# A change to a kernel

A Trainium2 kernel in raw Bass for eight cores. Each change is traced through the code before it is run; then its result is given, and at the end why.

## The inputs

From the reference program:

~~~python
D_MODEL = 1024
BATCH = 1
SEQ = 2048
DEPTH = 1
N_MIXERS = 2
ATTN_HEADS = 16
ATTN_KV_HEADS = 2
ATTN_HEAD_DIM = 64
WINDOW = 128
BLOCK = 128
ATTN_QKV_WIDTH = (ATTN_HEADS + 2 * ATTN_KV_HEADS) * ATTN_HEAD_DIM
MLSTM_HEADS = 8
MLSTM_QK_DIM = 64
MLSTM_V_DIM = 128
CHUNK = 64
MLSTM_IN_WIDTH = MLSTM_HEADS * (2 * MLSTM_QK_DIM + 2 * MLSTM_V_DIM) + 2 * MLSTM_HEADS
D_FF = 2816
CONV_WIDTH = 3
PLE_DIM = 256
LN_EPS = 1e-5
ALPHA = (2.0 * DEPTH) ** 0.25
BETA = (8.0 * DEPTH) ** -0.25
kernel_name = "hybrid_swa_sink_mlstm_convffn_deepnorm"
N_ATTN_LAYERS = _n_layers_of(0)
N_MLSTM_LAYERS = _n_layers_of(1)
_drawn_inputs = setup_inputs
def setup_inputs(seed: int = 0) -> dict:
    key = jax.random.key(seed)
    ks = jax.random.split(key, 24)
    nrm = lambda k, shape: jax.random.normal(k, shape, jnp.float32)
    NA, NM = N_ATTN_LAYERS, N_MLSTM_LAYERS
    f_bias = jnp.broadcast_to(jnp.linspace(3.0, 6.0, MLSTM_HEADS, dtype=jnp.float32), (NM, MLSTM_HEADS))
    mlstm_b_gates = jnp.concatenate(
        [0.1 * nrm(ks[8], (NM, MLSTM_HEADS)), f_bias + 0.1 * nrm(ks[9], (NM, MLSTM_HEADS))], axis=-1)
    return {
        "x": nrm(ks[0], (BATCH, SEQ, D_MODEL)),
        "p": nrm(ks[1], (DEPTH, BATCH, SEQ, PLE_DIM)),
        "attn_w_qkv": nrm(ks[2], (NA, D_MODEL, ATTN_QKV_WIDTH)) * D_MODEL ** -0.5,
        "attn_b_qkv": 0.02 * nrm(ks[3], (NA, ATTN_QKV_WIDTH)),
        "attn_sinks": 0.5 * nrm(ks[4], (NA, ATTN_HEADS)),
        "attn_w_o": nrm(ks[5], (NA, ATTN_HEADS * ATTN_HEAD_DIM, D_MODEL)) * (ATTN_HEADS * ATTN_HEAD_DIM) ** -0.5 * BETA,
        "mlstm_w_in": nrm(ks[6], (NM, D_MODEL, MLSTM_IN_WIDTH)) * D_MODEL ** -0.5,
        "mlstm_b_gates": mlstm_b_gates,
        "mlstm_w_out": nrm(ks[7], (NM, MLSTM_HEADS * MLSTM_V_DIM, D_MODEL)) * (MLSTM_HEADS * MLSTM_V_DIM) ** -0.5 * BETA,
        "ln1_g": 1.0 + 0.02 * nrm(ks[10], (DEPTH, D_MODEL)),
        "ln1_b": 0.02 * nrm(ks[11], (DEPTH, D_MODEL)),
        "ffn_w_up": nrm(ks[12], (DEPTH, D_MODEL, 2 * D_FF)) * D_MODEL ** -0.5,
        "ffn_conv_w": nrm(ks[13], (DEPTH, CONV_WIDTH, 2 * D_FF)) * CONV_WIDTH ** -0.5,
        "ffn_conv_b": 0.02 * nrm(ks[14], (DEPTH, 2 * D_FF)),
        "ffn_w_down": nrm(ks[15], (DEPTH, D_FF, D_MODEL)) * D_FF ** -0.5 * BETA,
        "ple_w": nrm(ks[16], (DEPTH, PLE_DIM, D_MODEL)) * PLE_DIM ** -0.5,
        "ple_gate_w": nrm(ks[17], (DEPTH, D_MODEL, D_MODEL)) * D_MODEL ** -0.5,
        "ple_gate_b": 0.02 * nrm(ks[18], (DEPTH, D_MODEL)),
        "ln2_g": 1.0 + 0.02 * nrm(ks[19], (DEPTH, D_MODEL)),
        "ln2_b": 0.02 * nrm(ks[20], (DEPTH, D_MODEL)),
    }
def setup_inputs(seed=0):
    import zlib
    import numpy as np
    out = dict(_drawn_inputs(seed))
    spreads = {}
    factors = {'attn_b_qkv': 5.879,
     'attn_sinks': 5.822,
     'ln1_g': 2.987,
     'ln1_b': 2.894,
     'ffn_conv_b': 6.984,
     'ple_gate_b': 64.0,
     'ln2_g': 8.07,
     'ln2_b': 8.379}
    for name, (base, spread) in spreads.items():
        noise = np.random.default_rng([zlib.crc32(name.encode()), seed]).standard_normal(out[name].shape)
        drawn = base * np.exp(spread * noise) if base else spread * noise
        out[name] = __import__('jax').numpy.asarray(drawn.astype(out[name].dtype))
    for name, factor in factors.items():
        out[name] = (out[name] * factor).astype(out[name].dtype)
    return out
~~~

## The kernel

This version passes the check below. Parts that the changes do not touch are left out, as marked.

~~~python
from contextlib import ExitStack
import numpy as np
import concourse.bass as bass
from concourse import mybir
F32 = mybir.dt.float32
F32R = mybir.dt.float32r
ALU = mybir.AluOpType
ACT = mybir.ActivationFunctionType
P = 128
CORES = 8
SEQ, D = 2048, 1024
HEADS, KV, HD = 16, 2, 64
PAIRS = HEADS // KV
FF, PLE = 2816, 256
WINDOW, CONV = 128, 3
KT = D // P
NF = FF // P
HALF = 512
TOK = SEQ // CORES
TB = TOK // P
HALO = CONV - 1
NQ = HALO + TOK
NK = WINDOW + NQ
HK = HALO + P
HR = HALO * PAIRS
# ... lines 26 to 28 left out
SLOPES = [2.0 ** (-8.0 * (h + 1) / HEADS) for h in range(HEADS)]
ORDER = ([("k", 0), ("q", 0), ("v", 0)] + [("q", j) for j in range(1, PAIRS)] + [("p", 0)]
# ... lines 31 to 33 left out
UNIT = {name: u for u, name in enumerate(ORDER)}
EARLY = 3
# ... lines 36 to 43 left out
C_BK = C_BQ + PAIRS
C_BV = C_BK + 1
C_END = C_BV + 1
T_DIST = 0
T_QS = T_DIST + TB * 2 * P
T_REAL = T_QS + PAIRS
T_END = T_REAL + 1
# ... lines 51 to 55 left out
Z_PARTS = [(0, 4), (4, 6), (6, 7), (7, 8)]
ZN_PARTS = [(0, 1), (1, 4), (4, 7), (7, 8)]
# ... lines 58 to 63 left out
def build(nc, xT, pT_in, w_qkv, w_o, w_ple, w_gate, w_up, w_down, columns, tables, halo_tables, sinks,
# ... lines 65 to 68 left out
    with ExitStack() as ctx:
# ... lines 70 to 79 left out
        def new(name, shape, dt=F32):
            return nc.alloc_sbuf_tensor_at(name, shape, dt, offset=room(size(shape)))
        def share(*tensors):
            place = room(max(sum(size(s) for _, s, _ in ts) for ts in tensors))
            made = []
            for ts in tensors:
                o = place
                for name, shape, dt in ts:
                    made.append(nc.alloc_sbuf_tensor_at(name, shape, dt, offset=o))
                    o += size(shape)
            return made
        raw = [new(f"raw{i}", [P, 1024]) for i in range(RAW)]
        split = [[new(f"w{i}{part}", [P, 1024], F32R) for part in ("h", "l")] for i in range(SPLIT)]
        x_raw = new("x_raw", [P, KT, NK])
        xh, xl, x1h, x1l = share([("xh", [P, KT, NK], F32R), ("xl", [P, KT, NK], F32R)],
                                 [("x1h", [P, KT, NQ], F32R), ("x1l", [P, KT, NQ], F32R)])
        qh, ql, g2_b, b2_b, gelu0, gelu1, acth0, acth1, acth2, actl0, actl1, actl2, tap0, tap1 = share(
            [("qh", [P, PAIRS, NQ], F32R), ("ql", [P, PAIRS, NQ], F32R)],
            [("g2_b", [P, D], F32), ("b2_b", [P, D], F32)] + [(f"gelu{i}", [P, TOK], F32) for i in range(2)]
            + [(f"act{part}{i}", [P, TOK], F32R) for part in "hl" for i in range(ACTS)]
# ... lines 100 to 106 stand in the diff
        ks = [new(f"k{part}", [P, NK], F32R) for part in ("h", "l")]
# ... lines 108 to 114 stand in the diff
        g1_b, b1_b, gate_bb = new("g1_b", [P, D]), new("b1_b", [P, D]), new("gate_bb", [P, D])
        cols, table = new("cols", [P, C_END]), new("table", [P, T_END])
        hal = new("hal", [P, H_END])
# ... lines 118 to 124 stand in the diff
        hsink, hm, hbias, hsmx, hesink, hden, hrden = (
            new(n, [P, KV]) for n in ("hsink", "hm", "hbias", "hsmx", "hesink", "hden", "hrden"))
        hmean, hvar = new("hmean", [P, HALO]), new("hvar", [P, HALO])
        hz, hsq = new("hz", [P, KT, HALO]), new("hsq", [P, KT, HALO])
        mhalf = new("mhalf", [P, HALO])
        stats, mv = new("stats", [P, TB, KT, 6]), new("mv", [P, TB, 2])
        rstd, shift = new("rstd", [P, TB, 1]), new("shift", [P, TB, 1])
        bank = [ctx.enter_context(nc.psum_tensor(f"bank{i}", [P, HALF], F32)) for i in range(8)]
        def sem(name):
            return ctx.enter_context(nc.semaphore(name))
        raw_in = [sem(f"raw_in{i}") for i in range(RAW)]
        early_in = [[sem(f"early_in{u}{i}") for i in range(2)] for u in range(EARLY)]
        early_hi, early_lo = sem("early_hi"), [sem("early_lo0"), sem("early_lo1")]
        x_in = [sem(f"x_in{i}") for i in range(KT)]
        cols_in, table_in, sinks_in, hal_in, p_in = (sem("cols_in"), sem("table_in"), sem("sinks_in"), sem("hal_in"),
                                                 sem("p_in"))
        rows1_in, rows2_in = sem("rows1_in"), sem("rows2_in")
        w_hi, w_lo_gp, w_lo_ve, w_used = sem("w_hi"), sem("w_lo_gp"), sem("w_lo_ve"), sem("w_used")
        const_ok, ident_ok, ones_ok = sem("const_ok"), sem("ident_ok"), sem("ones_ok")
        x_hi, x_lo, p_hi, p_lo = sem("x_hi"), sem("x_lo"), sem("p_hi"), sem("p_lo")
# ... lines 145 to 153 stand in the diff
        ple_ps, ple_ok = sem("ple_ps"), sem("ple_ok")
        z_ok, z_turned, z_read, ln1_ok, zn_ve, zn_act = sem("z_ok"), sem("z_turned"), sem("z_read"), sem("ln1_ok"), sem("zn_ve"), \
            sem("zn_act")
        x1_turned, x1_sum, x1_hi, x1_lo = sem("x1_turned"), sem("x1_sum"), sem("x1_hi"), sem("x1_lo")
        ln1_var, ln1_rstd, ln2_var, ln2_rstd, hz_var, hz_rstd = (sem("ln1_var"), sem("ln1_rstd"), sem("ln2_var"),
                                                                 sem("ln2_rstd"), sem("hz_var"), sem("hz_rstd"))
        hz_ps, hz_sq, hz_sum, hz_hi, hz_lo = sem("hz_ps"), sem("hz_sq"), sem("hz_sum"), sem("hz_hi"), sem("hz_lo")
        gate_ps, gate_sum, gate_sig, resid, rows1_ok = (sem("gate_ps"), sem("gate_sum"), sem("gate_sig"), sem("resid"),
                                                        sem("rows1_ok"))
# ... lines 163 to 169 stand in the diff
        def z_rows(b, n, end=None):
            end = end or n + 1
            if n == KT - 1:
                return bank[B_O[0]][:, b * P:(b + 1) * P]
            return bank[rows_bank(b, n // 4)][:, n % 4 * P:(n % 4 + end - n) * P]
        def q_bank(j):
            return bank[B_Q[(j + 1) % 2]]
        def up_bank(kind, f):
            return bank[f % 2 * 2 + (kind == "uu")]
        def used(kind, i):
            return w_used, UNIT[kind, i] + 1
# ... lines 181 to 184 left out
        def f32(ap):
            return ap.bitcast(F32)
        block = ctx.enter_context(nc.Block())
        @block.sync
        def _(sp):
# ... lines 190 to 197 left out
            def load_early(u, i):
                kind, n = ORDER[u]
                sp.dma_start(raw[u][:, i * HALF:(i + 1) * HALF],
                             weights[kind](n)[:, i * HALF:(i + 1) * HALF]).then_inc(early_in[u][i], 16)
# ... lines 202 to 205 left out
            sp.dma_start(cols[:, :], columns[:, :]).then_inc(cols_in, 16)
            for i in range(2):
                load_early(1, i)
            sp.dma_start(table[:, :], tables[:, :]).then_inc(table_in, 16)
            for i in range(2):
                load_early(2, i)
            sp.dma_start(sink_b[:, :, :].rearrange("p a j -> p (a j)"), sinks[0, :].partition_broadcast(P)).then_inc(sinks_in, 16)
# ... lines 213 to 215 left out
            sp.dma_start(p_raw[:, :, :], pT_in[:, :, :]).then_inc(p_in, 16)
# ... lines 217 to 227 left out
            for b, half, done, count in ((1, 0, y_ve, 1), (1, 1, y_ve, 2), (0, 0, y_gp, 1), (0, 1, y_ve, 3)):
                sp.wait_ge(done, count)
                sp.dma_start(out[b, :, half * HALF:(half + 1) * HALF],
                             y[:, b, half * HALF:(half + 1) * HALF]).then_inc(stored, 16)
            sp.wait_ge(stored, 16 * 2 * TB)
        @block.tensor
        def _(pe):
# ... lines 235 to 238 left out
            def stationary(u, o, x, x_ready=None):
                if u >= EARLY:
                    pe.wait_ge(*low_done(u))
                w = split[u % SPLIT]
                for k in range(KT):
                    if u < EARLY and k % (KT // 2) == 0:
                        pe.wait_ge(early_lo[k * 2 // KT], u + 1)
                    if x_ready == x_lo:
                        pe.wait_ge(x_lo, k + 1)
                    if x_ready == o_lo and k == PAIRS - 1:
                        pe.wait_ge(o_lo, PAIRS)
                    last = mm3(o, [blocks(w[i])[:, k, :] for i in range(2)], [x[i](k) for i in range(2)],
                               k == 0, k == KT - 1)
                last.then_inc(w_used, 1)
            def tokens(x, first, n):
                return [lambda k, i=i: x[i][:, k, first:first + n] for i in range(2)]
            def project_q(j):
                if j == 1:
                    pe.wait_ge(k_lo, 1)
                if j >= 2:
                    pe.wait_ge(q_lo, j - 1)
                stationary(UNIT["q", j], q_bank(j)[:, 0:NQ], tokens(xs, NK - NQ, NQ))
            def scores(j):
                pe.wait_ge(q_lo, j + 1)
                pe.wait_ge(k_lo, 1)
                if j >= 1:
                    pe.wait_ge(logits_ok, TB * j)
                for b in range(TB):
                    for n, (a, e) in enumerate(((0, 0), (0, 1), (1, 0))):
                        for h in range(KV):
                            last = pe.matmul(bank[B_QK[h]][:, b * 2 * P:(b + 1) * 2 * P],
                                             qs[a][h * HD:(h + 1) * HD, j, HALO + b * P:HALO + (b + 1) * P],
                                             ks[e][h * HD:(h + 1) * HD, HALO + b * P:HALO + (b + 2) * P],
                                             start=n == 0, stop=n == 2, skip_group_check=True)
                last.then_inc(qk_ps, 1)
            def turn_v():
# ... lines 275 to 311 stand in the diff
                    for h in range(KV):
                        last = pe.matmul(bank[B_Q[h]][:, 0:HK],
                                         hqs[a][h * HD:(h + 1) * HD, :],
                                         ks[e][h * HD:(h + 1) * HD, 0:HK],
                                         start=n == 0, stop=n == 2, skip_group_check=True)
                last.then_inc(h_qk, 1)
            def halo_turn_prob():
                pe.wait_ge(h_exp, 1)
                for h in range(KV):
                    pe.transpose(bank[B_Q[0]][:, h * HR:(h + 1) * HR], hprob[0:HR, h, HALO:HK], ident[0:HR, 0:HR])
                for h in range(KV):
                    last = pe.transpose(bank[B_Q[0]][0:HALO, (KV + h) * HR:(KV + h + 1) * HR], hprob[0:HR, h, 0:HALO],
                                        ident[0:HR, 0:HR])
                last.then_inc(h_turned, 1)
            def halo_weigh_v():
                pe.wait_ge(h_probT, 1)
                for h in range(KV):
                    s = slice(h * HD, (h + 1) * HD)
                    pe.matmul(bank[B_Q[1]][0:HR, s], hprobT[:, h, :], v[:, 0, s], start=True, stop=False,
                              skip_group_check=True)
# ... lines 332 to 334 left out
            def halo_turn_o():
                pe.wait_ge(h_o, 1)
                pe.transpose(bank[B_Q[0]][:, 0:HR], ho[0:HR, :], ident[0:HR, 0:HR]).then_inc(h_oT, 1)
            def embed(i, b, k):
                u = UNIT["p", i]
                if (b, k) == (0, 0):
                    pe.wait_ge(*low_done(u))
                    pe.wait_ge(p_lo, 1)
                if k == 0 and i == 0:
                    pe.wait_ge(logits_ok, TB * PAIRS)
# ... lines 345 to 354 left out
            def project_o(n):
                if n == 0:
                    pe.wait_ge(h_lo, 1)
                    pe.wait_ge(o_lo, PAIRS - 1)
# ... lines 359 to 381 left out
            def halo_mean(src):
                pe.matmul(bank[B_HALO][:, 0:KT * HALO], ones[:, :], src, start=True, stop=True,
                          skip_group_check=True).then_inc(hz_ps, 1)
# ... lines 385 to 408 left out
            def down(f):
                pe.wait_ge(*low_done(UNIT["d", f]))
# ... lines 411 to 417 left out
            def down_last():
                for b in range(TB):
                    for half in range(2):
                        for f in (NF - 2, NF - 1):
                            if (b, half) == (0, 0):
                                pe.wait_ge(*low_done(UNIT["d", f]))
                                pe.wait_ge(act_lo, f + 1)
                            last = down_part(f, b, half)
                        last.then_inc(down_ps, 1)
            pe.wait_ge(ones_ok, 1)
# ... lines 428 to 459 stand in the diff
                    turn_z(n - 1)
            embed(1, 0, 0)
            turn_z(KT - 1)
            embed(1, 0, 1)
            for k in range(2):
                embed(1, 1, k)
            keep_warm(WARM_LN1)
            turn_x1(0)
            turn_x1(1)
# ... lines 469 to 487 left out
        def _(sc):
            def copy(o, i):
                return sc.activation(o, i, ACT.Copy)
            def high(kind, i):
                u = UNIT[kind, i]
                sc.wait_ge(raw_in[u % RAW], 16 * (u // RAW + (u % RAW >= EARLY)))
                if u >= SPLIT:
                    sc.wait_ge(w_used, u - SPLIT + 1)
                copy(split[u % SPLIT][0][:, :], raw[u % RAW][:, :]).then_inc(w_hi, 1)
            def x_high(k):
                sc.wait_ge(x_in[k], 16)
                copy(xh[:, k, :], x_raw[:, k, :]).then_inc(x_hi, 1)
            def q_high(j):
                sc.wait_ge(q_sum, j + 1)
                copy(qh[:, j, :], q_bank(j)[:, 0:NQ]).then_inc(q_hi, 1)
            def exps(j):
# ... lines 504 to 515 stand in the diff
                    sc.activation(hprob[0:HR, h, :], hprob[0:HR, h, :], ACT.Exp, scale=hal[0:HR, H_SLOPE + h:H_SLOPE + h + 1],
                                  bias=hbias[0:HR, h:h + 1], accum_out=hden[0:HR, h:h + 1])
                sc.activation(hesink[0:HR, :], hsmx[0:HR, :], ACT.Exp).then_inc(h_exp, 1)
            def prob_out(j):
# ... lines 520 to 529 stand in the diff
                else:
                    sc.wait_ge(*used("p", i))
                copy(ple[:, b, i * HALF:(i + 1) * HALF], bank[B_PLE[b]][:, :]).then_inc(ple_ok, 1)
            def high_early(u, i):
                sc.wait_ge(early_in[u][i], 16)
                s = slice(i * HALF, (i + 1) * HALF)
                copy(split[u][0][:, s], raw[u][:, s]).then_inc(early_hi, 1)
            sc.wait_ge(ones_ok, 1)
            sc.activation(hesink[0:HR, :], ones[0:HR, 0:KV], ACT.Exp)
            for k in range(KT):
                x_high(k)
                if k in (0, 3):
                    high_early(0, k // 3)
            high_early(1, 0)
            high_early(1, 1)
            sc.wait_ge(k_sum, 1)
            copy(ks[0][:, :], bank[B_Q[0]][:, 0:NK]).then_inc(k_hi, 1)
            high_early(2, 0)
# ... lines 548 to 583 stand in the diff
                high("o", n)
            high("p", 1)
            for k in range(3):
                high("g", k)
            for b in range(TB):
                ple_out(1, b)
            sc.wait_ge(ln1_ok, 1)
            def normalise_z(part):
                n, end = ZN_PARTS[part]
                if part == len(ZN_PARTS) - 1:
                    sc.wait_ge(zn_ve, part + 1)
                sc.activation(zn[:, 1, n * P:end * P], z_rows(1, n, end), ACT.Identity, scale=rstd[:, 1, :],
                              bias=shift[:, 1, :]).then_inc(zn_act, 1)
            normalise_z(0)
            normalise_z(1)
            for k in range(KT):
                sc.wait_ge(x1_sum, k + 1)
                copy(x1h[:, k, HALO:NQ], bank[B_X1[k % 2]][:, 0:TOK]).then_inc(x1_hi, 1)
# ... lines 602 to 605 left out
                if k == KT - 2:
                    sc.wait_ge(hz_sum, 1)
                    copy(x1h[:, :, 0:HALO], hz[:, :, :]).then_inc(hz_hi, 1)
# ... lines 609 to 617 left out
            def new_tap(kind, a, f, free, done):
# ... lines 619 to 622 left out
                sc.activation(tap[a][:, :], up_bank(kind, f)[:, HALO:NQ], ACT.Identity, scale=cols[:, c + 2:c + 3],
                              bias=cols[:, c + 3:c + 4]).then_inc(done, 1)
            for f in range(NF):
# ... lines 626 to 632 left out
                sc.activation(gelu[f % 2][:, :], up_bank("ug", f)[:, 0:TOK], ACT.Gelu_apprx_tanh).then_inc(gelu_ok, 1)
# ... lines 634 to 638 left out
                copy(acts[f % ACTS][0][:, :], up_bank("uu", f)[:, 0:TOK]).then_inc(act_hi, 1)
# ... lines 640 to 644 left out
            for half in range(2):
                s = slice(half * HALF, (half + 1) * HALF)
                sc.activation(y[:, 0, s], y[:, 0, s], ACT.Identity, scale=rstd[:, 0, :], bias=shift[:, 0, :]).then_inc(y_act, 1)
        @block.vector
        def _(ve):
            def own():
                ve.drain()
            def low(kind, i):
                u = UNIT[kind, i]
                w = split[u % SPLIT]
                ve.wait_ge(w_hi, u + 1 - EARLY)
                ve.tensor_tensor(w[1][:, :], raw[u % RAW][:, :], f32(w[0][:, :]), ALU.subtract).then_inc(w_lo_ve, 1)
            def low_early(u, i):
                s = slice(i * HALF, (i + 1) * HALF)
                ve.wait_ge(early_hi, 2 * u + i + 1)
                ve.tensor_tensor(split[u][1][:, s], raw[u][:, s], f32(split[u][0][:, s]), ALU.subtract).then_inc(early_lo[i], 1)
            def add_q(j):
                ve.wait_ge(*used("q", j))
                ve.tensor_scalar(q_bank(j)[:, 0:NQ], q_bank(j)[:, 0:NQ], table[:, T_QS + j:T_QS + j + 1],
                                 bqs[:, j:j + 1], ALU.mult, ALU.add).then_inc(q_sum, 1)
# ... lines 665 to 708 stand in the diff
                if k == 0:
                    low_early(0, 0)
            low_early(1, 0)
            ve.wait_ge(cols_in, 16)
            ve.wait_ge(*used("k", 0))
            ve.tensor_scalar(bank[B_Q[0]][:, 0:NK], bank[B_Q[0]][:, 0:NK], cols[:, C_BK:C_BK + 1], None,
                             ALU.add).then_inc(k_sum, 1)
            ve.wait_ge(table_in, 16)
            ve.tensor_tensor(bqs[:, :], cols[:, C_BQ:C_BQ + PAIRS], table[:, T_QS:T_QS + PAIRS], ALU.mult)
            ve.wait_ge(k_hi, 1)
            ve.tensor_tensor(ks[1][:, :], bank[B_Q[0]][:, 0:NK], f32(ks[0][:, :]), ALU.subtract).then_inc(k_lo, 1)
            low_early(2, 0)
            own()
            add_q(0)
            low_q(0)
            ve.wait_ge(sinks_in, 16)
            ve.wait_ge(hal_in, 16)
            ve.tensor_scalar(nsink_b[:, :, :], sink_b[:, :, :], -1.0, None, ALU.mult)
# ... lines 727 to 737 stand in the diff
                    ve.wait_ge(h_qk, 1)
                    for h in range(KV):
                        ve.tensor_tensor_reduce(hprob[0:HR, h, :], bank[B_Q[h]][0:HR, 0:HK], hal[0:HR, H_DIST:H_DIST + HK],
                                                1.0, hsink[0:HR, h:h + 1], ALU.add, ALU.max, hm[0:HR, h:h + 1])
                    own()
                    ve.scalar_tensor_tensor(hbias[0:HR, :], hm[0:HR, :], -1.0, hal[0:HR, H_SLOPE:H_SLOPE + KV],
                                            ALU.mult, ALU.mult)
# ... lines 745 to 753 stand in the diff
                    ve.wait_ge(hq_zero, 1)
                    own()
# ... lines 756 to 784 stand in the diff
                for b in range(TB):
                    for n in range(first, end):
                        last = ln_stats(b, n, z_rows(b, n))
                return last
            def ln_var(b, parts):
                return ve.bn_aggr(mv[:, b, :], stats[:, b, 0:parts, :])
            def ln_shift(b):
                return ve.scalar_tensor_tensor(shift[:, b, :], mv[:, b, 0:1], -1.0, rstd[:, b, :], ALU.mult, ALU.mult)
            for n in range(KT):
                if n in (KT - 2, KT - 1):
                    first, end = Z_PARTS[n - KT + 2]
                    ve.wait_ge(z_turned, end)
                    ln1_stats(first, end).then_inc(z_read, 1)
                ve.wait_ge(*used("o", n))
                ve.scalar_tensor_tensor(x_raw[:, n, NK - NQ:NK], x_raw[:, n, NK - NQ:NK], ALPHA, bank[B_O[n % 2]][:, 0:NQ],
                                        ALU.mult, ALU.add).then_inc(z_ok, 1)
                if n % 2 == 0 and n + 3 < KT:
                    low("o", n + 3)
                if n == 1:
                    ve.wait_ge(rows1_in, 16 * 3)
                    ve.tensor_scalar(g1_b[:, :], g1_b[:, :], ALPHA, None, ALU.mult)
                    ve.tensor_scalar(b1_b[:, :], b1_b[:, :], ALPHA, None, ALU.mult).then_inc(rows1_ok, 1)
                if n == 5:
                    low("g", 1)
            for n, end in Z_PARTS[2:]:
                ve.wait_ge(z_turned, end)
# ... lines 811 to 818 left out
            def normalise_z(part):
                n, end = ZN_PARTS[part]
                ve.tensor_scalar(zn[:, 0, n * P:end * P], z_rows(0, n, end), mv[:, 0, 0:1], rstd[:, 0, :],
                                 ALU.subtract, ALU.mult).then_inc(zn_ve, 1)
            normalise_z(0)
            normalise_z(1)
            def add_x1(k):
                ve.wait_ge(x1_turned, k + 1)
                ve.tensor_scalar(bank[B_X1[k % 2]][:, 0:TOK], bank[B_X1[k % 2]][:, 0:TOK], cols[:, C_G1 + k:C_G1 + k + 1],
                                 cols[:, C_B1 + k:C_B1 + k + 1], ALU.mult, ALU.add).then_inc(x1_sum, 1)
# ... lines 829 to 835 left out
            def low_x1(k):
                ve.wait_ge(x1_hi, k + 1)
                ve.tensor_tensor(x1l[:, k, HALO:NQ], bank[B_X1[k % 2]][:, 0:TOK], f32(x1h[:, k, HALO:NQ]),
                                 ALU.subtract).then_inc(x1_lo, 1)
            def halo_ln1(k):
                if k == 1:
# ... lines 842 to 846 left out
                    ve.tensor_tensor(hsq[:, :, :], hz[:, :, :], hz[:, :, :], ALU.mult).then_inc(hz_sq, 1)
# ... lines 848 to 850 left out
                if k == 4:
# ... lines 852 to 858 left out
                    ve.tensor_scalar(hz[:, :, :], hz[:, :, :], table[:, T_REAL:T_REAL + 1], None, ALU.mult).then_inc(hz_sum, 1)
# ... lines 860 to 873 left out
            ve.tensor_tensor(x1l[:, :, 0:HALO], hz[:, :, :], f32(x1h[:, :, 0:HALO]), ALU.subtract).then_inc(hz_lo, 1)
            low("ug", 0)
            for half in range(2):
                s = slice(half * HALF, (half + 1) * HALF)
                for b in range(TB):
# ... lines 879 to 882 left out
                    ve.tensor_tensor(gate[:, b, s], bank[rows_bank(b, half)][:, :], gate_bb[:, s], ALU.add).then_inc(gate_sum, 1)
# ... lines 884 to 899 left out
            for f in range(NF):
# ... lines 901 to 905 left out
                ve.tensor_tensor(conv_u, conv_u, gelu[f % 2][:, :], ALU.mult).then_inc(prod_ok, 1)
# ... lines 907 to 911 left out
                ve.tensor_tensor(acts[f % ACTS][1][:, :], conv_u, f32(acts[f % ACTS][0][:, :]), ALU.subtract).then_inc(act_lo, 1)
# ... lines 913 to 931 left out
            for half in range(2):
                s = slice(half * HALF, (half + 1) * HALF)
                ve.scalar_tensor_tensor(y[:, 1, s], y[:, 1, s], rstd[:, 1, :], b2_b[:, s], ALU.mult, ALU.add).then_inc(y_ve, 1)
# ... lines 935 to 937 left out
            ve.tensor_tensor(y[:, 0, HALF:], y[:, 0, HALF:], b2_b[:, HALF:], ALU.add).then_inc(y_ve, 1)
        @block.gpsimd
        def _(gp):
            gp.memset(ones[:, :], 1.0 / D).then_inc(ones_ok, 1)
            gp.memset(ident[:, :], 0.0).then_inc(const_ok, 1)
# ... lines 943 to 946 left out
            gp.wait_ge(const_ok, 1)
            gp.affine_select(out=ident[:, :], in_=ident[:, :], compare_op=ALU.not_equal, fill=1.0, base=0,
                             pattern=[[-1, P]], channel_multiplier=1).then_inc(ident_ok, 1)
            def lows(first, end):
                for u in range(first, end):
                    if not low_on_vector(u):
                        w = split[u % SPLIT]
                        gp.wait_ge(w_hi, u + 1 - EARLY)
                        gp.tensor_tensor(w[1][:, :], raw[u % RAW][:, :], f32(w[0][:, :]), ALU.subtract).then_inc(w_lo_gp, 1)
            def inverse_deviation(o, var):
                gp.tensor_scalar(o, var, EPS, None, ALU.add)
                gp.drain()
                return gp.tensor_tensor(o, o, mhalf[:, 0:o.shape[-1]], ALU.pow)
            for u in range(EARLY):
# ... lines 961 to 970 stand in the diff
            gp.wait_ge(hz_var, 1)
            inverse_deviation(hvar[:, :], hvar[:, :]).then_inc(hz_rstd, 1)
            gp.wait_ge(rows1_ok, 1)
            for b in range(TB):
                gp.wait_ge(zn_act if b else zn_ve, len(ZN_PARTS))
                gp.tensor_tensor(y[:, b, :], zn[:, b, :], g1_b[:, :], ALU.mult)
                gp.drain()
                gp.tensor_tensor(y[:, b, :], y[:, b, :], b1_b[:, :], ALU.add).then_inc(resid, 1)
            lows(UNIT["ug", 0], len(ORDER))
            gp.wait_ge(rows2_in, 16 * 2)
            for b in range(TB):
                gp.wait_ge(ln2_var, b + 1)
                inverse_deviation(rstd[:, b, :], mv[:, b, 1:2]).then_inc(ln2_rstd, 1)
            gp.wait_ge(y_act, 1)
            gp.tensor_tensor(y[:, 0, 0:HALF], y[:, 0, 0:HALF], g2_b[:, 0:HALF], ALU.mult)
            gp.drain()
            gp.tensor_tensor(y[:, 0, 0:HALF], y[:, 0, 0:HALF], b2_b[:, 0:HALF], ALU.add).then_inc(y_gp, 1)
def halo_and_tokens(a, core, before):
    first = core * TOK - before
# ... lines 990 to 993 left out
def shape_tables(core):
# ... lines 995 to 997 left out
    table = np.zeros((P, T_END), np.float32)
# ... lines 999 to 1016 left out
def kernel(**inputs):
# ... lines 1018 to 1029 left out
        bq.transpose(0, 2, 1).reshape(P, PAIRS), bkv.T], axis=1)
# ... lines 1031 to 1043 left out
    for core in range(CORES):
        table, halo = shape_tables(core)
# ... lines 1046 to 1057 left out
~~~

## The check

Each version is built for the chip and then run in the instruction-level simulator with its race detector on. The run must end, and the outputs must be finite and agree with the reference within bounds. A version can fail by a data race, a semaphore race, a deadlock, NaN or inf, wrong values, a read of memory that it has not written, or a refusal by the build. The simulator fills memory that was never written with NaN and refuses most reads of bytes that still belong to an earlier tile. The race detector takes semaphore waits and drains, with what follows from them, as order. Queue order serves between TensorE's matmuls and transposes, except in the row-tile case below; on another engine it does not order a compute instruction's write after an earlier compute instruction's read, whatever the distance. It also counts as data races, when nothing orders them, two engines on one PSUM bank and 32-partition quadrant, reads included; two matmuls from different row tiles of one tiling mode into one bank and quadrant; and two Pool instructions in which different Q7 cores both read or both write the same 16 partitions, the cores being counted from each operand's start partition. A wait on an engine's compute instruction covers its earlier compute instructions. Most reads of SBUF or PSUM bytes last written under another tensor's name are refused, padding included.

## Change 1, to the kernel above

~~~diff
--- before.py
+++ after.py
@@ -100,7 +100,7 @@
             + [(f"tap{i}", [P, TOK], F32) for i in range(2)])
         oh, ol, zn, gate = share([("oh", [P, PAIRS, NQ], F32R), ("ol", [P, PAIRS, NQ], F32R)],
                                  [("zn", [P, TB, D], F32), ("gate", [P, TB, D], F32)])
-        prob, probT, y = share([("prob", [P, TB, KV, 2 * P], F32), ("probT", [P, TB, 2, KV, P], F32)],
+        prob, probT, y = share([("prob", [P, 2, TB, KV, 2 * P], F32), ("probT", [P, 2 * TB, KV, P], F32)],
                                [("y", [P, TB, D], F32)])
         xs, x1s, qs, os_ = (xh, xl), (x1h, x1l), (qh, ql), (oh, ol)
         acts, gelu, tap = ((acth0, actl0), (acth1, actl1), (acth2, actl2)), (gelu0, gelu1), (tap0, tap1)
@@ -108,7 +108,6 @@
         v_tmp = new("v_tmp", [P, NK])
         v = new("v", [P, TB + 1, P])
         v_first = new("v_first", [P, P])
-        o_tok = new("o_tok", [P, TB, KV * HD])
         ple = new("ple", [P, TB, D])
         p_raw = new("p_raw", [P, 2, TOK])
         ps_ = [new(f"p{part}", [P, 2, TOK], F32R) for part in ("h", "l")]
@@ -118,7 +117,7 @@
         ident, ones = new("ident", [P, P]), new("ones", [P, P])
         sink_b, nsink_b = new("sink_b", [P, KV, PAIRS]), new("nsink_b", [P, KV, PAIRS])
         bqs = new("bqs", [P, PAIRS])
-        negm, smx, esink, den, rden = (new(n, [P, 2, TB, KV]) for n in ("negm", "smx", "esink", "den", "rden"))
+        negm, esink, den, rden = (new(n, [P, 2, TB, KV]) for n in ("negm", "esink", "den", "rden"))
         hprob, hprobT, hprobT_first = new("hprob", [P, KV, HK]), new("hprobT", [P, KV, HR]), new("hprobT_first", [P, KV, HR])
         hqs = [new(f"hq{part}", [P, P], F32R) for part in ("h", "l")]
         ho = new("ho", [P, KV * HD])
@@ -145,9 +144,10 @@
         k_sum, k_hi, k_lo = sem("k_sum"), sem("k_hi"), sem("k_lo")
         v_sum, v_turned, v_ok = sem("v_sum"), sem("v_turned"), sem("v_ok")
         q_sum, q_hi, q_lo = sem("q_sum"), sem("q_hi"), sem("q_lo")
-        qk_ps, logits_ok, sink_arg, exps_ok = sem("qk_ps"), sem("logits_ok"), sem("sink_arg"), sem("exps_ok")
+        qk_ps, logits_ok, exps_ok, rden_ok, scaled_ok = (sem("qk_ps"), sem("logits_ok"), sem("exps_ok"), sem("rden_ok"),
+                                                         sem("scaled_ok"))
         esink_ok, prob_turned, probT_ok = sem("esink_ok"), sem("prob_turned"), [sem("probT_ok0"), sem("probT_ok1")]
-        pv_ps, o_ok, o_turned, o_hi, o_lo = sem("pv_ps"), sem("o_ok"), sem("o_turned"), sem("o_hi"), sem("o_lo")
+        pv_ps, o_lo = sem("pv_ps"), sem("o_lo")
         hq_zero, hq_ok = sem("hq_zero"), sem("hq_ok")
         h_qk, h_max, h_exp, h_turned, h_probT = sem("h_qk"), sem("h_max"), sem("h_exp"), sem("h_turned"), sem("h_probT")
         h_pv, h_o, h_oT, h_hi, h_lo = sem("h_pv"), sem("h_o"), sem("h_oT"), sem("h_hi"), sem("h_lo")
@@ -163,7 +163,7 @@
         tapg_ok, tapu_ok, convg_ok, gelu_ok = sem("tapg_ok"), sem("tapu_ok"), sem("convg_ok"), sem("gelu_ok")
         prod_ok, act_hi, act_lo, down_ps = sem("prod_ok"), sem("act_hi"), sem("act_lo"), sem("down_ps")
         ln2_ok, y_act, y_ve, y_gp, stored = sem("ln2_ok"), sem("y_act"), sem("y_ve"), sem("y_gp"), sem("stored")
-        B_Q, B_QK, B_PT, B_PV, B_OT = (0, 1), (2, 3), (4, 5), 6, 7
+        B_Q, B_QK, B_PT, B_PV, B_V, B_VT = (0, 1), (2, 3), (4, 5), (6, 7), 6, 7
         B_O, B_X1, B_PLE, B_HALO = (0, 1), (1, 2), (2, 3), 3
         def rows_bank(b, half):
             return 4 + 2 * half + b
@@ -275,37 +275,30 @@
                 pe.wait_ge(v_sum, 1)
                 pe.wait_ge(ident_ok, 1)
                 for i in range(TB + 1):
-                    pe.transpose(bank[B_OT][:, i * P:(i + 1) * P], v_tmp[:, HALO + i * P:HALO + (i + 1) * P], ident[:, :])
-                pe.transpose(bank[B_OT][0:HALO, HALF - P:HALF], v_tmp[:, 0:HALO], ident[:, :]).then_inc(v_turned, 1)
+                    pe.transpose(bank[B_VT][:, i * P:(i + 1) * P], v_tmp[:, HALO + i * P:HALO + (i + 1) * P], ident[:, :])
+                pe.transpose(bank[B_VT][0:HALO, HALF - P:HALF], v_tmp[:, 0:HALO], ident[:, :]).then_inc(v_turned, 1)
             def turn_prob(j):
                 for b in range(TB):
-                    pe.wait_ge(exps_ok, j * TB + b + 1)
+                    pe.wait_ge(scaled_ok, j * TB + b + 1)
                     if j >= 1:
                         pe.wait_ge(probT_ok[b], j)
                     for kt in range(2):
                         for h in range(KV):
                             last = pe.transpose(bank[B_PT[b]][:, (2 * kt + h) * P:(2 * kt + h + 1) * P],
-                                                prob[:, b, h, kt * P:(kt + 1) * P], ident[:, :])
+                                                prob[:, j % 2, b, h, kt * P:(kt + 1) * P], ident[:, :])
                     last.then_inc(prob_turned, 1)
             def weigh_v(j):
                 pe.wait_ge(v_ok, 1)
-                if j >= 1:
-                    pe.wait_ge(o_ok, j)
+                if j >= 2:
+                    pe.wait_ge(o_lo, j - 1)
                 for b in range(TB):
                     pe.wait_ge(probT_ok[b], j + 1)
+                for t, first, end in ((1, 0, TOK), (0, 0, P), (2, P, TOK)):
+                    slots = slice(1, 3) if t == 1 else slice(t * 3 // 2, t * 3 // 2 + 1)
                     for h in range(KV):
-                        for kt in range(2):
-                            last = pe.matmul(bank[B_PV][:, (b * KV + h) * HD:(b * KV + h + 1) * HD],
-                                             probT[:, b, kt, h, :], v[:, b + kt, h * HD:(h + 1) * HD],
-                                             start=kt == 0, stop=kt == 1, skip_group_check=True)
+                        last = pe.matmul(bank[B_PV[j % 2]][h * HD:(h + 1) * HD, first:end], v[:, t, h * HD:(h + 1) * HD],
+                                         probT[:, slots, h, :], start=t == 1, stop=t == 2, skip_group_check=True)
                 last.then_inc(pv_ps, 1)
-            def turn_o(j):
-                pe.wait_ge(o_ok, j + 1)
-                if j >= 1:
-                    pe.wait_ge(o_lo, j)
-                for b in range(TB):
-                    last = pe.transpose(bank[B_OT][:, b * P:(b + 1) * P], o_tok[:, b, :], ident[:, :])
-                last.then_inc(o_turned, 1)
             def halo_scores():
                 pe.wait_ge(hq_ok, 1)
                 for n, (a, e) in enumerate(((0, 0), (0, 1), (1, 0))):
@@ -428,32 +421,30 @@
             keep_warm(WARM_START)
             stationary(UNIT["k", 0], bank[B_Q[0]][:, 0:NK], tokens(xs, 0, NK), x_lo)
             project_q(0)
-            stationary(UNIT["v", 0], bank[B_PV][:, 0:NK], tokens(xs, 0, NK))
+            stationary(UNIT["v", 0], bank[B_V][:, 0:NK], tokens(xs, 0, NK))
             for j in range(PAIRS - 1):
                 scores(j)
                 if j == 0:
                     turn_v()
+                project_q(j + 1)
                 if j >= 2:
-                    turn_o(j - 2)
-                project_q(j + 1)
+                    weigh_v(j - 2)
                 if j >= 1:
-                    weigh_v(j - 1)
-                turn_prob(j)
+                    turn_prob(j - 1)
             scores(PAIRS - 1)
             halo_scores()
-            turn_o(PAIRS - 3)
-            weigh_v(PAIRS - 2)
+            weigh_v(PAIRS - 3)
+            turn_prob(PAIRS - 2)
             for k in range(2):
                 embed(0, 0, k)
+            weigh_v(PAIRS - 2)
+            halo_turn_prob()
             turn_prob(PAIRS - 1)
-            halo_turn_prob()
-            turn_o(PAIRS - 2)
             halo_weigh_v()
-            weigh_v(PAIRS - 1)
             halo_turn_o()
             for k in range(2):
                 embed(0, 1, k)
-            turn_o(PAIRS - 1)
+            weigh_v(PAIRS - 1)
             for n in range(KT):
                 project_o(n)
                 if n >= 1:
@@ -504,12 +495,14 @@
                 for b in range(TB):
                     sc.wait_ge(logits_ok, j * TB + b + 1)
                     for h in range(KV):
-                        last = sc.activation(prob[:, b, h, :], prob[:, b, h, :], ACT.Exp, scale=-1.0,
+                        last = sc.activation(prob[:, j % 2, b, h, :], prob[:, j % 2, b, h, :], ACT.Exp, scale=-1.0,
                                              bias=negm[:, j % 2, b, h:h + 1], accum_out=den[:, j % 2, b, h:h + 1])
                     last.then_inc(exps_ok, 1)
             def exp_sink(j):
-                sc.wait_ge(sink_arg, j + 1)
-                sc.activation(esink[:, j % 2], smx[:, j % 2], ACT.Exp).then_inc(esink_ok, 1)
+                for h in range(KV):
+                    last = sc.activation(esink[:, j % 2, :, h:h + 1], negm[:, j % 2, :, h:h + 1], ACT.Exp,
+                                         bias=sink_b[:, h, j:j + 1])
+                last.then_inc(esink_ok, 1)
             def halo_exps():
                 sc.wait_ge(h_max, 1)
                 for h in range(KV):
@@ -520,10 +513,7 @@
                 sc.wait_ge(prob_turned, j * TB + 1)
                 if j >= 1:
                     sc.wait_ge(pv_ps, j)
-                copy(probT[:, 0].rearrange("p a h q -> p (a h q)"), bank[B_PT[0]][:, :]).then_inc(probT_ok[0], 1)
-            def o_high(j):
-                sc.wait_ge(o_turned, j + 1)
-                copy(oh[:, j, HALO:NQ], bank[B_OT][:, 0:TOK]).then_inc(o_hi, 1)
+                copy(probT[:, 0:2].rearrange("p a h q -> p (a h q)"), bank[B_PT[0]][:, :]).then_inc(probT_ok[0], 1)
             def ple_out(i, b):
                 if b == 0:
                     sc.wait_ge(ple_ps, i + 1)
@@ -548,36 +538,33 @@
             high_early(2, 1)
             q_high(0)
             high("q", 1)
+            high("q", 2)
             for j in range(PAIRS):
-                if j >= 1:
-                    prob_out(j - 1)
-                if j + 2 < PAIRS:
-                    high("q", j + 2)
-                elif j + 2 == PAIRS:
+                if j >= 2:
+                    prob_out(j - 2)
+                if j + 3 < PAIRS:
+                    high("q", j + 3)
+                elif j + 3 == PAIRS:
                     high("p", 0)
                 else:
-                    high("o", 0)
-                    high("o", 1)
+                    high("o", j + 2 - PAIRS)
                 if j == 0:
                     sc.wait_ge(v_turned, 1)
-                    copy(v[:, :, :].rearrange("p t d -> p (t d)"), bank[B_OT][:, 0:HALF - P])
-                    copy(v_first[0:HALO, :], bank[B_OT][0:HALO, HALF - P:HALF]).then_inc(v_ok, 1)
+                    copy(v[:, :, :].rearrange("p t d -> p (t d)"), bank[B_VT][:, 0:HALF - P])
+                    copy(v_first[0:HALO, :], bank[B_VT][0:HALO, HALF - P:HALF]).then_inc(v_ok, 1)
                 if j == 1:
                     sc.wait_ge(p_in, 16)
                     copy(ps_[0][:, :, :], p_raw[:, :, :]).then_inc(p_hi, 1)
                 exps(j)
-                if j >= 2:
-                    o_high(j - 2)
                 if j == PAIRS - 1:
                     halo_exps()
-                exp_sink(j)
                 if j + 1 < PAIRS:
                     q_high(j + 1)
+                exp_sink(j)
+            prob_out(PAIRS - 2)
             prob_out(PAIRS - 1)
-            o_high(PAIRS - 2)
             sc.wait_ge(h_oT, 1)
             copy(oh[:, :, 0:HALO], bank[B_Q[0]][:, 0:HR].rearrange("p (t j) -> p j t", t=HALO)).then_inc(h_hi, 1)
-            o_high(PAIRS - 1)
             for b in range(TB):
                 ple_out(0, b)
             for n in range(2, KT):
@@ -665,44 +652,34 @@
             def low_q(j):
                 ve.wait_ge(q_hi, j + 1)
                 ve.tensor_tensor(ql[:, j, :], q_bank(j)[:, 0:NQ], f32(qh[:, j, :]), ALU.subtract).then_inc(q_lo, 1)
-            def logits(j):
-                ve.wait_ge(qk_ps, j + 1)
-                if j >= 1:
-                    ve.wait_ge(prob_turned, TB * j)
-                for b in range(TB):
-                    for h in range(KV):
-                        last = ve.tensor_tensor_reduce(prob[:, b, h, :], bank[B_QK[h]][:, b * 2 * P:(b + 1) * 2 * P],
-                                                       table[:, T_DIST + b * 2 * P:T_DIST + (b + 1) * 2 * P],
-                                                       -SLOPES[h * PAIRS + j], nsink_b[:, h, j:j + 1],
-                                                       ALU.add, ALU.min, negm[:, j % 2, b, h:h + 1])
-                    last.then_inc(logits_ok, 1)
-                own()
-                ve.tensor_tensor(smx[:, j % 2], negm[:, j % 2],
-                                 sink_b[:, :, j].unsqueeze(1).to_broadcast([P, TB, KV]), ALU.add).then_inc(sink_arg, 1)
+            def logits(j, b):
+                if b == 0:
+                    ve.wait_ge(qk_ps, j + 1)
+                    if j >= 2:
+                        ve.wait_ge(prob_turned, TB * (j - 1))
+                for h in range(KV):
+                    last = ve.tensor_tensor_reduce(prob[:, j % 2, b, h, :], bank[B_QK[h]][:, b * 2 * P:(b + 1) * 2 * P],
+                                                   table[:, T_DIST + b * 2 * P:T_DIST + (b + 1) * 2 * P],
+                                                   -SLOPES[h * PAIRS + j], nsink_b[:, h, j:j + 1],
+                                                   ALU.add, ALU.min, negm[:, j % 2, b, h:h + 1])
+                last.then_inc(logits_ok, 1)
             def inverse(j):
                 ve.wait_ge(exps_ok, TB * (j + 1))
                 ve.wait_ge(esink_ok, j + 1)
                 ve.tensor_tensor(den[:, j % 2], den[:, j % 2], esink[:, j % 2], ALU.add)
                 own()
-                ve.reciprocal(rden[:, j % 2], den[:, j % 2])
-                own()
+                ve.reciprocal(rden[:, j % 2], den[:, j % 2]).then_inc(rden_ok, 1)
             def prob_out(j):
                 ve.wait_ge(prob_turned, j * TB + 2)
                 if j >= 1:
                     ve.wait_ge(pv_ps, j)
-                ve.tensor_copy(probT[:, 1].rearrange("p a h q -> p (a h q)"), bank[B_PT[1]][:, :]).then_inc(probT_ok[1], 1)
-            def normalise(j):
+                ve.tensor_copy(probT[:, 2:4].rearrange("p a h q -> p (a h q)"), bank[B_PT[1]][:, :]).then_inc(probT_ok[1], 1)
+            def out_o(j):
+                pv = bank[B_PV[j % 2]][:, 0:TOK]
                 ve.wait_ge(pv_ps, j + 1)
-                if j >= 1:
-                    ve.wait_ge(o_turned, j)
-                ve.tensor_tensor(o_tok[:, :, :].rearrange("p b (h d) -> p (b h) d", h=KV),
-                                 bank[B_PV][:, 0:TB * KV * HD].rearrange("p (c d) -> p c d", d=HD),
-                                 rden[:, j % 2].rearrange("p b h -> p (b h)").unsqueeze(2).to_broadcast([P, TB * KV, HD]),
-                                 ALU.mult).then_inc(o_ok, 1)
-            def low_o(j):
-                ve.wait_ge(o_hi, j + 1)
-                ve.tensor_tensor(ol[:, j, HALO:NQ], bank[B_OT][:, 0:TOK], f32(oh[:, j, HALO:NQ]),
-                                 ALU.subtract).then_inc(o_lo, 1)
+                ve.tensor_copy(oh[:, j, HALO:NQ], pv)
+                own()
+                ve.tensor_tensor(ol[:, j, HALO:NQ], pv, f32(oh[:, j, HALO:NQ]), ALU.subtract).then_inc(o_lo, 1)
             for k in range(KT):
                 ve.wait_ge(x_hi, k + 1)
                 ve.tensor_tensor(xl[:, k, :], x_raw[:, k, :], f32(xh[:, k, :]), ALU.subtract).then_inc(x_lo, 1)
@@ -727,11 +704,14 @@
             ve.tensor_tensor(hsink[0:HR, :], hal[0:HR, H_SINK:H_SINK + KV], hal[0:HR, H_INV:H_INV + KV], ALU.mult)
             own()
             ve.wait_ge(*used("v", 0))
-            ve.tensor_scalar(v_tmp[:, :], bank[B_PV][:, 0:NK], cols[:, C_BV:C_BV + 1], None, ALU.add).then_inc(v_sum, 1)
+            ve.tensor_scalar(v_tmp[:, :], bank[B_V][:, 0:NK], cols[:, C_BV:C_BV + 1], None, ALU.add).then_inc(v_sum, 1)
             for j in range(PAIRS):
+                if j >= 2:
+                    prob_out(j - 2)
+                logits(j, 0)
                 if j >= 1:
-                    prob_out(j - 1)
-                logits(j)
+                    inverse(j - 1)
+                logits(j, 1)
                 if j + 1 < PAIRS:
                     add_q(j + 1)
                 if j == PAIRS - 1:
@@ -745,9 +725,7 @@
                     own()
                     ve.tensor_tensor(hsmx[0:HR, :], hal[0:HR, H_SINK:H_SINK + KV], hbias[0:HR, :], ALU.add).then_inc(h_max, 1)
                 if j >= 2:
-                    low_o(j - 2)
-                if j >= 1:
-                    inverse(j - 1)
+                    out_o(j - 2)
                 if j + 1 < PAIRS:
                     low_q(j + 1)
                 if j + 1 == PAIRS - 1:
@@ -756,29 +734,27 @@
                     for i in range(2):
                         last = ve.tensor_copy(hqs[i][:, 0:HR].rearrange("d (t j) -> d j t", t=HALO), f32(qs[i][:, :, 0:HALO]))
                     last.then_inc(hq_ok, 1)
-                if j >= 1:
-                    normalise(j - 1)
+            prob_out(PAIRS - 2)
+            inverse(PAIRS - 1)
+            out_o(PAIRS - 2)
             ve.wait_ge(h_turned, 1)
             ve.tensor_copy(hprobT[:, :, :].rearrange("p h r -> p (h r)"), bank[B_Q[0]][:, 0:KV * HR])
             ve.tensor_copy(hprobT_first[0:HALO, :, :].rearrange("p h r -> p (h r)"),
                            bank[B_Q[0]][0:HALO, KV * HR:2 * KV * HR]).then_inc(h_probT, 1)
-            prob_out(PAIRS - 1)
-            low_o(PAIRS - 2)
             ve.wait_ge(h_exp, 1)
             ve.tensor_tensor(hden[0:HR, :], hden[0:HR, :], hesink[0:HR, :], ALU.add)
             own()
             ve.reciprocal(hrden[0:HR, :], hden[0:HR, :])
-            inverse(PAIRS - 1)
+            prob_out(PAIRS - 1)
             ve.wait_ge(h_pv, 1)
             ve.tensor_tensor(ho[0:HR, :].rearrange("r (h d) -> r h d", h=KV),
                              bank[B_Q[1]][0:HR, 0:KV * HD].rearrange("r (h d) -> r h d", h=KV),
                              hrden[0:HR, :].unsqueeze(2).to_broadcast([HR, KV, HD]), ALU.mult).then_inc(h_o, 1)
-            normalise(PAIRS - 1)
             ve.wait_ge(h_hi, 1)
             ve.tensor_tensor(ol[:, :, 0:HALO], bank[B_Q[0]][:, 0:HR].rearrange("p (t j) -> p j t", t=HALO),
                              f32(oh[:, :, 0:HALO]), ALU.subtract).then_inc(h_lo, 1)
             low("o", 1)
-            low_o(PAIRS - 1)
+            out_o(PAIRS - 1)
             def ln_stats(b, part, src):
                 return ve.bn_stats(stats[:, b, part, :], src)
             def ln1_stats(first, end):
@@ -961,10 +937,26 @@
                 gp.wait_ge(early_hi, 2 * u + 2)
                 gp.tensor_tensor(split[u][1][:, HALF:], raw[u][:, HALF:], f32(split[u][0][:, HALF:]),
                                  ALU.subtract).then_inc(early_lo[1], 1)
-            lows(EARLY, UNIT["q", 3])
-            gp.wait_ge(p_hi, 1)
-            gp.tensor_tensor(ps_[1][:, :, :], p_raw[:, :, :], f32(ps_[0][:, :, :]), ALU.subtract).then_inc(p_lo, 1)
-            lows(UNIT["q", 3], UNIT["g", 3])
+            def scale(j):
+                gp.wait_ge(rden_ok, j + 1)
+                for b in range(TB):
+                    for h in range(KV):
+                        last = gp.tensor_scalar(prob[:, j % 2, b, h, :], prob[:, j % 2, b, h, :],
+                                                rden[:, j % 2, b, h:h + 1], 1.0, ALU.mult, ALU.mult)
+                    last.then_inc(scaled_ok, 1)
+            lows(EARLY, UNIT["q", 4])
+            for j in range(PAIRS):
+                scale(j)
+                if j + 4 < PAIRS:
+                    lows(UNIT["q", j + 4], UNIT["q", j + 4] + 1)
+                elif j + 4 == PAIRS:
+                    lows(UNIT["p", 0], UNIT["p", 0] + 1)
+                elif j + 3 == PAIRS:
+                    lows(UNIT["o", 0], UNIT["o", 0] + 1)
+                if j == 1:
+                    gp.wait_ge(p_hi, 1)
+                    gp.tensor_tensor(ps_[1][:, :, :], p_raw[:, :, :], f32(ps_[0][:, :, :]), ALU.subtract).then_inc(p_lo, 1)
+            lows(UNIT["o", 1], UNIT["g", 3])
             gp.wait_ge(ln1_var, 1)
             inverse_deviation(rstd[:, :, 0], mv[:, :, 1]).then_inc(ln1_rstd, 1)
             lows(UNIT["g", 3], UNIT["ug", 0])
~~~

### Trace

1. The hunks in order.
 - prob becomes [P,2,TB,KV,256] and probT [P,4,KV,128], both overlaid with y; o_tok and smx are removed.
 - Semaphores: sink_arg, o_ok, o_turned and o_hi are dropped; rden_ok and scaled_ok are added. B_PV becomes (6,7), B_V is 6, B_VT is 7.
 - PE: turn_prob waits scaled_ok. weigh_v writes the output already transposed. turn_o is gone. The loop and tail are reordered.
 - ScalarE: exps indexes j%2, exp_sink reads negm with bias sink_b, prob_out lags by two, high runs one unit further ahead, o_high is gone.
 - VectorE: logits(j,b) is split and loses its drain. inverse loses its trailing drain and increments rden_ok. normalise and low_o become out_o. The tail is reordered.
 - Pool: scale(j) multiplies prob by rden, and lows are interleaved with it.

2. Space. Old prob+probT is 4096+4096 B, new is 8192+4096 B, so the overlay grows 4096 B. o_tok gives back 1024 B, and smx a little. RAW, SPLIT and the room sizes are left out, so no total can be formed.

3. weigh_v shapes. Slots are 2b+kt, and v tile b+kt is needed. t=1 takes slots 1:3 into columns 0:256, which is (b0,kt1) and (b1,kt0), both v[:,1]. t=0 gives slice(0,1) into 0:128. t=2 gives slice(3,4) into 128:256. All four products land once. Output partitions are h*64 to h*64+63, with M=64 at column tiles 0 and 64 and K=128, so there is one row tile. Does `start=t == 1` of h=1 clear bits of h=0? The Trainium skill's PSUM page makes the zero region bank × written quadrants: h=0 clears quadrants 0,1 and h=1 clears 2,3. The later t=0 and t=2 matmuls add on set bits. Closed.

4. probT copies. Bank B_PT[b] holds (2*kt+h)*128, and `probT[:, 0:2]` and `probT[:, 2:4]` flatten as (a h q). They match. prob rows are queries and rden is per query row, so scaling before the transpose equals the old scaling after it.

5. exp_sink: exp(negm + sink_b[:,h,j]) is the old exp(smx). negm(j) is complete, since exps(j) waited `logits_ok` 2j+2. VectorE waited sinks_in before logits, so sink_b is ordered too.

6. Double buffer reuse.
 - prob[j%2] is rewritten by logits(j,0) after `prob_turned` 2(j-1), so turn_prob(j-2) is done; for j=2 the count is 2, and for j=7 it is 12.
 - negm(j) against exp_sink(j-2): inverse(j-2), earlier on VectorE, waited esink_ok j-1.
 - den(j): exps(j) waits logits_ok 2j+1, which follows inverse(j-2).
 - rden(j): inverse(j) follows prob_out(j-1), whose prob_turned 2j rests on scaled_ok 2j, so scale(j-2) has read.
 These close.

7. Banks 6 and 7. VectorE reads bank 6 for v_tmp before v_sum, and turn_v waits v_sum before PE reaches weigh_v(0). ScalarE reads bank 7 before v_ok, and weigh_v waits v_ok. Reuse at j=2 waits o_lo 1, and at j=7 waits o_lo 6, which is out_o(5), bank 7. out_o has a drain between writing oh and reading it back. The halo columns of oh come later, through h_oT, which needs h_o after out_o(6). Closed.

8. Deadlock, first trips. PE: scores(0), turn_v, project_q(1); scores(1), project_q(2), turn_prob(0). turn_prob(0) needs scale(0), which needs inverse(0) in VectorE's j=1, which needs exps_ok 2 and esink_ok 1. ScalarE gives these in j=0 after q_high(1), fed by add_q(1). It moves.
 Middle, j=4: weigh_v(2) needs both prob_out(2), fed by turn_prob(2) of PE's j=3. turn_prob(3) needs inverse(3), between logits(4,0) and logits(4,1). Pool has done lows through q6 before scale(3), and ScalarE's high q6 came at j=3. It moves.

9. Deadlock, end. Pool low p0 after scale(4) waits ScalarE's high at j=5; low o0 after scale(5) waits the high at j=6, before exps(6). Neither high needs scale(5) or later. PE: weigh_v(5), turn_prob(6), embed (logits_ok 16), weigh_v(6), halo_turn_prob, turn_prob(7), fed by inverse(7) and scale(7). VectorE's out_o(6) gets pv_ps 7 from weigh_v(6). h_turned, h_probT, h_pv, h_o, h_oT and h_hi follow, then weigh_v(7) and out_o(7). SPLIT is at least EARLY=3; o1 (unit 12 if o0 follows p0) would need at most w_used 10, met by q7's projection. No cycle in the printed lines.

10. Removed drains. The old logits ended in `own()`. What relied on it? Only smx, now gone; add_q(j+1) reads bqs, drained at the start, and the hqs copy still has its own drain. The old inverse had two drains, and calls to it have moved. What stood after each old call? In the loop, normalise read rden; now only Pool reads rden, behind rden_ok. In the tail the old order was `ve.reciprocal(hrden[0:HR, :], hden[0:HR, :])`, `inverse(PAIRS-1)`, `ve.wait_ge(h_pv, 1)`, then the multiply into ho reading hrden. The drains in inverse stood between hrden's write and its read.

11. The new tail is `ve.reciprocal(hrden...)`, `prob_out(PAIRS - 1)`, `ve.wait_ge(h_pv, 1)`, and `ve.tensor_tensor(ho..., hrden[0:HR, :].unsqueeze(2)...)`. prob_out holds two waits and one tensor_copy, with no drain. Could a wait cover the reciprocal?
 - It has no then_inc. The first VectorE increment after it is probT_ok[1]=8, on that copy, waited on by weigh_v(7), which PE issues after halo_turn_o.
 - prob_turned 16 depends on scaled_ok 16, hence rden_ok 8, from inverse(7), before the reciprocal.
 - pv_ps 7 is weigh_v(6), also earlier.
 - h_pv comes from halo_weigh_v, which waits h_probT, incremented before the reciprocal; the earlier PE work needs nothing later.
 So no chain returns to the reciprocal. The write of hrden and its read in the next-but-one VectorE instruction are unordered by any semaphore or drain.

12. Does VectorE's queue order serve? The Trainium skill's VectorE page says the per-op DRAIN does not make a same-engine read-after-write safe. It also reports that one intervening DVE op removed the staleness on silicon, so the value may well be right there. The check, however, takes waits and drains as order, and queue order as order only on TensorE. The other short statistics, such as hden before its reciprocal, still have `own()`.

13. Forecast. Values, counts, bank ownership and progress all close. The remaining fault is the hrden write and read without a drain, present on every schedule: a data race on SBUF. The residual doubt is whether the intervening copy satisfies the detector.

Verdict before the run: it fails with a data race (chance of passing: 14 in 100).

### Result

The version failed with a data race.

~~~text
RaceCondition: Single-core race (core 0)
READ(hrden_129) without proper synchronization with prior op WRITE(hrden_129) which is DVE instruction #146, but this READ is only synchronized with DVE instructions through #145.
Prior Instruction I-3783 : DVE Reciprocal out=[dt.float32@hrden_129_set:[[2, 16], [1, 2]]] in=[dt.float32@hden_128_set:[[2, 16], [1, 2]]] 
Current Instruction I-3788 : DVE TensorTensor wait:S[h_pv]>=1 out=[dt.float32@ho_122_set:[[128, 16], [1, 128]]] in=[dt.float32@bank1_set:[[512, 16], [1, 128]], dt.float32@hrden_129_set:[[2, 16], [1, 2], [0, 64]]] op=AluOpType.mult  update:S[h_o]++1
~~~

## Trying a fix

Steps 10 and 11 found this fault. READ(hrden_129) is I-3788, the multiply into ho that waits only h_pv; the prior WRITE is I-3783, the reciprocal, DVE instruction #146, while order reaches #145 only. A drain between them is missing; placed right behind the reciprocal, it restores what the moved inverse supplied.

~~~diff
--- before.py
+++ after.py
@@ -746,4 +746,5 @@
             own()
             ve.reciprocal(hrden[0:HR, :], hden[0:HR, :])
+            own()
             prob_out(PAIRS - 1)
             ve.wait_ge(h_pv, 1)
~~~

The drain stands after the write of hrden and before its only read, so the reported pair is ordered. It waits only for earlier VectorE work, adds no semaphore count and no space, and can close no cycle. The trace found values, banks and double buffers in order. The remaining risk is a second race that this report hid, for instance in the reordered tail or in Pool's scale against prob. Chance of passing: 77 in 100.

The patched version passed the check.

The pass confirms that a drain between the reciprocal and the multiply answers the whole check; the patched version was not run on a chip. It is a cure, a real order at the place of the fault. A `then_inc` on the reciprocal with a VectorE wait before the multiply would also order the pair. No hunk of change 1 was tested alone.

## Why change 1 failed

The deciding rule is the check's: waits and drains order, and queue order serves only on TensorE. Before the change, the `own()` calls inside `inverse(PAIRS - 1)` protected `hrden`, although that helper never names it. The copy that took its place brings no order.

On a chip, the Trainium skill's VectorE page reports the back-to-back read as stale, but cured by one intervening DVE op, and the `tensor_copy` is one. So the failing version would likely read right values (not run). That is a measurement and not a guarantee.

The trace in hindsight. The forecast was right, and by the real cause: step 10 found what the moved call had carried, and step 11 decided it. One wording in step 10 is false: the old `logits` did not end in `own()`, since the `smx` addition followed that drain. Nothing turns on it, because only `smx` relied on the drain. Step 8 places both counts after `q_high(1)`, but in ScalarE's j=0 `exps(0)` gives exps_ok 2 before `q_high(1)`, and only esink_ok 1 comes after it; the progress argument stands. Recounted, prob_turned 16, probT_ok[1] 8, pv_ps 7, o_lo 6 and the 4096 B growth hold. Step 2 left the total open, and step 9 rested partly on the left-out `ORDER` and `SPLIT` lines. The failing run settles the doubt of step 13: one intervening copy does not satisfy the detector. The patched version, one drain away, passed: its build settles space, and its run settles deadlock in the simulator.

To carry over. When a helper containing drains is moved or loses one, list every pair of accesses to the same bytes on that engine, at least one of them a write, that its drains separated at the old call site. Include buffers that the helper never names, and check that a wait or drain still orders each pair.
